# A change to a kernel

A Trainium2 kernel in Tile. Each change is traced through the code before it is run; then its result is given, and at the end why.

## The inputs

From the reference program:

~~~python
D_MODEL = 1024
BATCH = 1
SEQ = 256
DEPTH = 1
HEAD_DIM = 64
Q_BLOCK = 128
A_HEADS = 4
IDX_HEADS = 4
IDX_DIM = 32
DSA_TOPK = 256
B_HEADS = 4
N_NSA_KV = 6
CMP_BLOCK = 32
CMP_STRIDE = 16
CMP_HIDDEN = 256
SLC_BLOCK = 64
SLC_TOPN = 16
WINDOW = 512
FORCE_SCORE = 1e9
C_HEADS = 4
C_VDIM = 2 * HEAD_DIM
N_BUCKETS = 32
MAX_DISTANCE = 128
N_BIAS_HEADS = A_HEADS + B_HEADS + C_HEADS
N_EXPERTS = 32
TOP_K = 4
D_FF = D_MODEL
SWIGLU_LIMIT = 7.0
SWIGLU_ALPHA = 1.702
DN_ALPHA = (2 * DEPTH) ** 0.25
DN_BETA = (8 * DEPTH) ** -0.25
LN_EPS = 1e-5
A_W = A_HEADS * HEAD_DIM
B_W = B_HEADS * HEAD_DIM
C_W = C_HEADS * C_VDIM
IN_SIZES = (A_HEADS * HEAD_DIM, HEAD_DIM, HEAD_DIM,
            IDX_HEADS * IDX_DIM, IDX_DIM, IDX_HEADS,
            B_HEADS * HEAD_DIM, N_NSA_KV * HEAD_DIM, 3 * B_HEADS,
            C_HEADS * 2 * HEAD_DIM, C_HEADS * 2 * HEAD_DIM, C_W,
            3 * D_MODEL)
D_IN = sum(IN_SIZES)
kernel_name = "hybrid_dsa_nsa_diff_moe_deepnorm_adaln"
def setup_inputs(seed: int = 0) -> dict:
    key = jax.random.key(seed)
    ks = jax.random.split(key, 32)
    L, D = DEPTH, D_MODEL
    cmp_in = CMP_BLOCK * HEAD_DIM
    return {
        "x": _normal(ks[0], (BATCH, SEQ, D), 1.0),
        "c": _normal(ks[1], (BATCH, D), 1.0),
        "rel_bias": _normal(ks[2], (N_BUCKETS, N_BIAS_HEADS), 0.5),
        "mod_attn_w": _normal(ks[3], (L, D, 3 * D), 0.1 * D ** -0.5),
        "mod_attn_b": _normal(ks[4], (L, 3 * D), 0.02),
        "w_in": _normal(ks[5], (L, D, D_IN), D ** -0.5),
        "cmp_pos": _normal(ks[6], (L, 2, CMP_BLOCK, HEAD_DIM), 0.1),
        "cmp_w1": _normal(ks[7], (L, 2, cmp_in, CMP_HIDDEN), cmp_in ** -0.5),
        "cmp_w2": _normal(ks[8], (L, 2, CMP_HIDDEN, HEAD_DIM), CMP_HIDDEN ** -0.5),
        "diff_lambda": _normal(ks[9], (L, 4, HEAD_DIM), 0.1),
        "diff_norm_g": 1.0 + _normal(ks[10], (L, C_VDIM), 0.02),
        "w_branch_a": _normal(ks[11], (L, A_W, D), A_W ** -0.5),
        "w_branch_b": _normal(ks[12], (L, B_W, D), B_W ** -0.5),
        "w_branch_c": _normal(ks[13], (L, C_W, D), C_W ** -0.5),
        "w_out": _normal(ks[14], (L, D, D), DN_BETA * D ** -0.5),
        "ln1_g": 1.0 + _normal(ks[15], (L, D), 0.02),
        "ln1_b": _normal(ks[16], (L, D), 0.02),
        "mod_ffn_w": _normal(ks[17], (L, D, 3 * D), 0.1 * D ** -0.5),
        "mod_ffn_b": _normal(ks[18], (L, 3 * D), 0.02),
        "router_w": _normal(ks[19], (L, D, N_EXPERTS), D ** -0.5),
        "router_b": _normal(ks[20], (L, N_EXPERTS), 0.01),
        "exp_w_gu": _normal(ks[21], (L, N_EXPERTS, D, 2 * D_FF), D ** -0.5),
        "exp_b_gu": _normal(ks[22], (L, N_EXPERTS, 2 * D_FF), 0.02),
        "exp_w_down": _normal(ks[23], (L, N_EXPERTS, D_FF, D), DN_BETA * D_FF ** -0.5),
        "exp_b_down": _normal(ks[24], (L, N_EXPERTS, D), 0.02),
        "ln2_g": 1.0 + _normal(ks[25], (L, D), 0.02),
        "ln2_b": _normal(ks[26], (L, D), 0.02),
    }
def setup_inputs(seed=0):
    import zlib
    import numpy as np
    out = dict(_drawn_inputs(seed))
    spreads = {}
    factors = {'cmp_pos': 3.288,
     'diff_lambda': 5.356,
     'diff_norm_g': 6.158,
     'router_b': 4.155,
     'exp_b_gu': 8.0,
     'exp_b_down': 6.38,
     'ln2_g': 2.801,
     'ln2_b': 2.803}
    for name, (base, spread) in spreads.items():
        noise = np.random.default_rng([zlib.crc32(name.encode()), seed]).standard_normal(out[name].shape)
        drawn = base * np.exp(spread * noise) if base else spread * noise
        out[name] = __import__('jax').numpy.asarray(drawn.astype(out[name].dtype))
    for name, factor in factors.items():
        out[name] = (out[name] * factor).astype(out[name].dtype)
    return out
~~~

## The kernel

This version passes the check below. Parts that the changes do not touch are left out, as marked.

~~~python
import math
from contextlib import ExitStack
import numpy as np
import concourse.bass as bass
import concourse.tile as tile
from concourse import mybir
F32 = mybir.dt.float32
F32R = mybir.dt.float32r
I32 = mybir.dt.int32
AF = mybir.ActivationFunctionType
OP = mybir.AluOpType
AX = mybir.AxisListType
S = 256
D = 1024
NE = 32
LAM_INIT = 0.2
ALPHA = 2.0 ** 0.25
EPS = 1e-5
NEG = -1e30
TAKEN = -3e38
BIG = 1000.0
CAP = 128
HALF = 64
RAW_BUFS = 5
AHEAD = 4
CONSTS = {}
def _constants():
    p = np.arange(128)[:, None]
    j = np.arange(128)[None, :]
    parts = [
        ("ident", (p == j)),
        ("upper", (p < j)),
        ("ones", np.ones((128, 128))),
        ("fold", (p % 64 == np.arange(64)[None, :])),
        ("fold16", (p % 16 == np.arange(16)[None, :])),
        ("iota", np.where(j < CAP, j - BIG, 0.0) + 0 * p),
        ("iota_hi", j + CAP - BIG + 0 * p),
        ("iota_dup", j % 64 - BIG + 0 * p),
        ("diag", np.where(j <= p, 0.0, NEG)),
        ("cmp0", np.where(16 * np.arange(32)[None, :] + 31 <= p, 0.0, NEG)),
        ("cmp1", np.where((16 * np.arange(32)[None, :] + 31 <= p + 128) & (np.arange(32)[None, :] < 15), 0.0, NEG)),
        ("iota32", np.arange(32)[None, :] + 0 * p),
        ("key", 31 - np.arange(32)[None, :] + np.where(np.arange(32)[None, :] == 0, 1e6, 0) + 0 * p),
        ("id32", (p % 32 == np.arange(32)[None, :])),
        ("row", p),
    ]
    at, arrays = 0, []
    for name, a in parts:
        a = np.asarray(a, np.float32)
        CONSTS[name] = (at, a.shape[1])
        at += a.shape[1]
        arrays.append(a)
    return np.ascontiguousarray(np.concatenate(arrays, 1))
def _buckets():
    v = np.arange(384)
    d = 255 - v
    n = np.maximum(d, 0)
    nf = np.maximum(n, 1).astype(np.float32)
    large = 16 + (np.log(nf / np.float32(16)) / np.float32(math.log(8.0)) * np.float32(16)).astype(np.int32)
    b = np.where(n < 16, n, np.minimum(large, 31))
    one = np.zeros((33, 384), np.float32)
    one[b[d >= 0], v[d >= 0]] = 1.0
    one[32, d < 0] = NEG
    return one
class Stream:
    def __init__(self, nc, pool, ahead):
        self.nc, self.pool, self.ahead = nc, pool, ahead
        self.todo, self.highs, self.lows, self.parts, self.at = [], 0, 0, {}, {}
        self.extra = None
    def raw(self, ap, n=2048):
        r = self.pool.tile([128, 2048], F32, tag="raw", name="raw", bufs=RAW_BUFS)
        self.nc.sync.dma_start(out=r[:, :n], in_=ap)
        return r
    def tile(self, tag, half=None):
        if self.extra is not None and half % 7 < 3:
            return self.extra.tile([128, 1024], F32R, tag=tag + "2", name=tag, bufs=3)
        return self.pool.tile([128, 1024], F32R, tag=tag, name=tag, bufs=4)
    def add(self, key, get, n=2048):
        self.at[key] = len(self.todo)
        self.todo.append((key, get, n))
    def high(self, last):
        while self.highs <= min(last, 2 * len(self.todo) - 1):
            half = self.highs
            u, s = divmod(half, 2)
            key, get, n = self.todo[u]
            if s == 0:
                self.cur = self.raw(get(), n)
            m = n // 2
            src = self.cur[:, s * m:(s + 1) * m]
            hi = self.tile("hi", half)
            self.nc.scalar.activation(hi[:, :m], src, AF.Copy)
            self.parts[half] = [src, hi, None, m]
            self.highs += 1
    def low(self, last):
        while self.lows <= min(last, self.highs - 1):
            part = self.parts[self.lows]
            src, hi, _, m = part
            part[2] = self.tile("lo", self.lows)
            self.nc.vector.tensor_sub(part[2][:, :m], src, hi[:, :m].bitcast(F32))
            self.lows += 1
    def ensure(self, half):
        while self.lows <= min(half, 2 * len(self.todo) - 1):
            self.high(self.lows)
            self.low(self.lows)
    def use(self, key, s):
        h = 2 * self.at[key] + s
        if self.extra is None:
            self.ensure(h + self.ahead)
        _, hi, lo, m = self.parts.pop(h)
        return lambda a, w: (hi[:, a:a + w], lo[:, a:a + w])
def body(tc, A, taps=None):
    nc = tc.nc
    ctx = ExitStack()
    V, ACT, PE, POOL = nc.vector, nc.scalar, nc.tensor, nc.gpsimd
    with ctx:
        wp = ctx.enter_context(tc.tile_pool(name="w", bufs=1))
        cp = ctx.enter_context(tc.tile_pool(name="const", bufs=1))
        psp = ctx.enter_context(tc.tile_pool(name="ps", bufs=8, space=bass.MemoryType.PSUM))
        dp = ctx.enter_context(tc.tile_pool(name="dram", bufs=1, space=bass.MemoryType.DRAM))
        ctx.enter_context(tc.manual_schedule(engines={mybir.EngineType.PE, mybir.EngineType.SP, mybir.EngineType.Pool}))
        W = Stream(nc, wp, 3)
        def ps():
            return psp.tile([128, 512], F32, tag="b", name="b")
        def mm(out, x, w, start, stop, **kw):
            PE.matmul(out, x, w, start=start, stop=stop, skip_group_check=True, **kw)
        def mm3(out, w, xh, xl, start, stop):
            mm(out, w[0], xh, start, False)
            mm(out, w[1], xh, False, False)
            mm(out, w[0], xl, False, stop)
        def mm3b(out, xh, xl, w, start, stop):
            mm(out, xh, w[0], start, False)
            mm(out, xh, w[1], False, False)
            mm(out, xl, w[0], False, stop)
        cst = cp.tile([128, A["cst"].shape[1]], F32, name="cst")
        def C(name, rows=128):
            at, n = CONSTS[name]
            return cst[:rows, at:at + n]
        eps = cp.tile([128, 1], F32, name="eps")
        V.memset(eps, EPS)
        scol = cp.tile([128, 8], F32, name="scol")
        pp = cp.tile([128, 2, 64], F32, name="pp")
        cnt = cp.tile([128, 32], F32, name="cnt")
        def s8(shape, name, dt=F32):
            return cp.tile(shape, dt, tag="s8", name=name, bufs=6)
# ... lines 145 to 147 left out
        with p1:
            q = p1.enter_context(tc.tile_pool(name="p1", bufs=1))
            def s4(name, shape=(128, D)):
                return q.tile(list(shape), F32, tag="s4", name=name, bufs=8)
# ... lines 152 to 160 left out
            POOL.dma_start(out=mb, in_=A["moda_b"])
            crow = s4("crow")
            nc.sync.dma_start(out=crow, in_=A["crow"].partition_broadcast(128))
            xT = s8([128, 8, S], "xT")
            moda = {0: W.raw(A["moda"][0])}
            nc.sync.dma_start(out=xT[:, 0:2], in_=A["xT"][:, 0:2])
            wg1 = {0: W.raw(A["wg1"][0], 1504)}
            srow = s4("srow")
# ... lines 169 to 178 left out
            POOL.memset(tab, 1.0)
            def small_loads():
                nc.sync.dma_start(out=ccol, in_=A["ccol"])
                nc.sync.dma_start(out=cst, in_=A["cst"])
                nc.sync.dma_start(out=tab[0:32], in_=A["rel"])
                nc.sync.dma_start(out=onehot, in_=A["onehot"])
                nc.sync.dma_start(out=pos, in_=A["cpos"])
                for dup in range(2):
                    nc.sync.dma_start(out=w2[:, :, :, dup], in_=A["cw2"])
                nc.sync.dma_start(out=dl, in_=A["dlam"].partition_broadcast(128))
                nc.sync.dma_start(out=gC, in_=A["dnorm"].partition_broadcast(128))
                nc.sync.dma_start(out=rw, in_=A["rw"])
                nc.sync.dma_start(out=rb, in_=A["rb"].partition_broadcast(128))
# ... lines 192 to 194 left out
            hh = s8([128, 8, S], "hh", F32R)
            hl = s8([128, 8, S], "hl", F32R)
            g1 = [ps() for _ in range(7)]
            g1w = {}
            def g1_prepare(k):
                r = moda.pop(k) if k in moda else W.raw(A["moda"][k])
                w = wg1.pop(k) if k in wg1 else W.raw(A["wg1"][k], 1504)
                if k in (2, 4, 6):
                    nc.sync.dma_start(out=xT[:, k:k + 2], in_=A["xT"][:, k:k + 2])
                if k == 7:
                    small_loads()
                junk = s4("junk")
# ... lines 207 to 213 left out
                ACT.activation(hh[:, k], ht, AF.Copy)
                V.tensor_sub(hl[:, k], ht, hh[:, k].bitcast(F32))
                for half, pieces in enumerate((
# ... lines 217 to 221 left out
                )):
                    hi, lo = W.tile("hi"), W.tile("lo")
                    def view(t, a, b, how):
                        if how is None:
                            return t[:, a:b]
                        return t[:, a:b].rearrange(how, e=src.shape[-1], c=src.shape[1])
                    for a, b, src, how in pieces:
                        ACT.activation(view(hi, a, b, how), src, AF.Copy)
                    for a, b, src, how in pieces:
                        V.tensor_sub(view(lo, a, b, how), src, view(hi.bitcast(F32), a, b, how))
                    g1w[k, half] = (hi, lo)
            def g1_multiply(k):
                for half in range(2):
                    hi, lo = g1w.pop((k, half))
                    for n in range(7):
                        blk = 7 * half + n
# ... lines 238 to 248 left out
            W.add("u0", lambda: A["wu0"], 1664)
            for u in range(4):
                W.add(("c", u), lambda u=u: A["wck"][u] if u < 2 else A["wcv"][u - 2])
                W.add(("cmp", u), lambda u=u: A["cw1"][u // 2, u % 2])
            for u in range(12):
                W.add(("mg", u), lambda u=u: A["wmg"][u])
            for name, u in (("br", 0), ("br", 1), ("out", 0), ("br", 2), ("out", 1), ("br", 3), ("out", 2), ("out", 3)):
                W.add((name, u), lambda name=name, u=u: A["w" + name][u])
            W.ensure(2)
            qT = s8([128, 8, S], "qT")
            kT = s4("kT", (128, 3, S))
# ... lines 260 to 264 left out
            ACT.activation(ix[:, 0], g1[0][:, 0:256], AF.Copy)
            V.tensor_copy(ix[:, 1], g1[5][:, 0:256])
            ACT.activation(qT[:, 0], g1[0][:, 256:512], AF.Copy, scale=0.125)
            V.tensor_copy(kT[:, 0], g1[5][:, 256:512])
            V.tensor_scalar(qT[:, 7], g1[4][:, 0:256], 0.125, None, op0=OP.mult)
            ACT.activation(kvt[0:64, 0, 0:255], g1[4][0:64, 257:512], AF.Copy)
            ACT.activation(kvt[64:128, 1], g1[4][64:128, 256:512], AF.Copy)
            V.tensor_copy(kv[0:64, 0], g1[4][0:64, 256:512])
            V.tensor_copy(kv[64:128, 1, 0:255], g1[4][64:128, 257:512])
            POOL.dma_start(out=kv[64:128, 0, 0:255], in_=kvt[0:64, 0, 0:255])
            POOL.dma_start(out=kv[0:64, 1], in_=kvt[64:128, 1])
            ACT.activation(qT[:, 1:3], bank(1), AF.Copy, scale=0.125)
            V.tensor_copy(kT[:, 1:3], bank(6))
            ACT.activation(qT[:, 3:5], bank(2), AF.Copy, scale=0.125)
            ACT.activation(qT[:, 5:7], bank(3), AF.Copy, scale=0.125)
            vpad = s4("vpad", (128, 2, 448))
            POOL.memset(vpad, 0.0)
# ... lines 282 to 284 left out
            for s in range(2):
                w = W.use("u0", s)
# ... lines 287 to 297 left out
            POOL.dma_start(out=bd, in_=brow)
            POOL.dma_start(out=skew, in_=bd[:, None, :].to_broadcast([12, 128, 384]))
            src = skew[:]
            def bias_tile(f):
                t = s4("bias", (128, 4, 256))
                POOL.dma_start(out=t, in_=bass.AP(tensor=src.tensor, offset=src.offset + 127 + f * 4 * 128 * 384,
                                                  ap=[[383, 128], [128 * 384, 4], [1, 256]]))
                return t
            for i in range(2):
                ACT.activation(vpad[:, i, 0:384].rearrange("p (c e) -> p c e", c=3)[:, :, 64:128],
                               bb[i][:, 0:192].rearrange("p (c e) -> p c e", c=3), AF.Copy)
# ... lines 309 to 331 left out
            def take(rounds):
                for _ in range(rounds):
# ... lines 334 to 338 left out
            for j in range(2):
# ... lines 340 to 344 left out
                ACT.activation(bs[:, :, 0], blk, AF.Copy)
# ... lines 346 to 348 left out
            def compress(u):
                j, kh = divmod(u, 2)
                for s in range(2):
                    w = W.use(("cmp", u), s)
# ... lines 353 to 357 left out
            ckT = s4("ckT", (128, 4, S))
            bk = [ps(), ps()]
            cv = s4("cv", (128, 2, 512))
            for u in range(2):
                for s in range(2):
                    w = W.use(("c", u), s)
# ... lines 364 to 374 left out
            for u in range(2):
                for s in range(2):
                    w = W.use(("c", 2 + u), s)
                    if u == 0:
                        ACT.activation(ckT[:, 2 * s:2 * s + 2], bk[s].rearrange("p (a t) -> p a t", a=2), AF.Copy)
# ... lines 380 to 386 left out
            for i in range(2):
                ACT.activation(cv[:, i], bb[i], AF.Copy)
            hp = s2("hp", (32, 512))
            ACT.activation(hp, hb[:32], AF.Copy)
# ... lines 391 to 399 left out
            POOL.memset(hidv, 0.0)
            vc = s1("vc", (128, 2, 128))
            POOL.memset(vc, 0.0)
            Pc = s1("Pc", (128, 2, 4, 32))
            POOL.memset(Pc, 0.0)
# ... lines 405 to 454 left out
            def compressed_6():
# ... lines 456 to 458 left out
                ACT.activation(PcT, b[:, 0:256], AF.Copy)
            tg = {}
            tgx = s8([128, 4, 512], "tgx")
            gbank = {}
            def gate_half(u, s):
                w = W.use(("mg", u), s)
# ... lines 465 to 477 left out
            def mod_row(r0, bias_row, done):
                state = {}
                def half(n):
                    if n == 0:
                        state["a"] = s4("acc")
                        POOL.memset(state["a"], 0.0)
                        POOL.dma_start(out=state["a"][0:1, :], in_=A["rows"][bias_row:bias_row + 1])
                    if n % 2 == 0:
                        state["r"] = W.raw(A["modg"][r0 + n // 2])
# ... lines 487 to 493 left out
                return [lambda n=n: half(n) for n in range(8)] + [total]
            def row(i):
                t = s4("row")
                POOL.dma_start(out=t, in_=A["rows"][i].partition_broadcast(128))
                return t
            def g1h_done(b, c):
                if c.start == 0:
                    R["g1h"] = s4("g1h")
                V.tensor_scalar(R["g1h"][:, c], b, 1.0, 0.5, op0=OP.add, op1=OP.mult)
            def scale_done(b, c):
                if c.start == 0:
                    R["G2"], R["B2"], R["ln1g"], R["ln1b"] = s4("G2"), s4("B2"), row(4), row(5)
# ... lines 506 to 509 left out
            def gate2_done(b, c):
                if c.start == 0:
                    R["g2"] = s4("g2")
# ... lines 513 to 517 left out
            oh = s8([128, 8, S], "oh", F32R)
            ol = s8([128, 8, S], "ol", F32R)
# ... lines 520 to 533 left out
            class Map:
# ... lines 535 to 555 left out
                def factor(self):
                    for i, a in SIDES:
                        POOL.tensor_scalar(self.P[:, a], self.P[:, a], self.sm[:, i:i + 1], None, op0=OP.mult)
                def transposes(self):
# ... lines 560 to 563 left out
                    ACT.activation(self.PT, b[:, :384], AF.Copy)
            class PairMap(Map):
# ... lines 566 to 568 left out
                def factor(self):
                    if self.gate is not None:
                        V.tensor_mul(self.sm, self.sm, self.gate)
                    super().factor()
                def product(self):
# ... lines 574 to 578 left out
                    mm(o[:, 128:256], vpad[:, 1, a], self.PT[:, 256:384], False, self.last and self.gate is None)
                    if self.last and self.gate is not None:
                        mm(o[:, 0:256], vc[:, self.k - 2], PcT, False, True)
                def finish(self):
                    if self.last:
                        o = self.o["b"]
                        ACT.activation(oh[:, self.k], o[:, 0:256], AF.Copy)
# ... lines 586 to 613 left out
            def combine(h):
                cb = s15("cb")
                POOL.tensor_tensor(cb[:, LEFT], bias[0][:, h, 128:256], work[:, LEFT], OP.add)
                POOL.tensor_tensor(cb[:, RIGHT], bias[0][:, h, 0:256], work[:, RIGHT], OP.add)
# ... lines 618 to 647 left out
            for step in range(n_maps + 4):
                for f in before.get(step, []):
                    f()
                if pending is not None:
# ... lines 652 to 680 left out
            def rest(n):
                nonlocal pending
                for _ in range(n):
                    if pending is not None:
# ... lines 685 to 699 left out
            for i in range(2):
                b = ps()
                for h in range(4):
                    PE.transpose(b[:, h * 128:(h + 1) * 128], on[i][:, h * 128:(h + 1) * 128], C("ident"))
                b3 = b.rearrange("p (h t) -> p h t", h=4)
                t = slice(i * 128, (i + 1) * 128)
                ACT.activation(oh[:, 4:8, t], b3, AF.Copy)
                V.tensor_sub(ol[:, 4:8, t], b3, oh[:, 4:8, t].bitcast(F32))
            rest(len(halves))
            rest(1)
            for u in range(12):
                W.add((0, u), lambda u=u: A["wexp"][0, u])
            yb, mt = {}, {}
            def branches(dq):
                banks = [ps(), ps(), ps()]
                for s in range(2):
                    w = W.use(("br", dq), s)
                    for g, (k0, k1) in enumerate(((0, 2), (2, 4), (4, 8))):
                        for blk in range(2):
                            for k in range(max(k0, 4 * s), min(k1, 4 * s + 4)):
                                mm3(banks[g][:, blk * 256:blk * 256 + 256], w((k - 4 * s) * 256 + blk * 128, 128),
                                    oh[:, k], ol[:, k], k == k0 and blk == 0, k == k1 - 1)
                yb[dq] = banks
            def merge(dq):
                m = s2("m")
                for g in range(3):
                    t, b = tg[dq, g], yb[dq][g]
                    V.scalar_tensor_tensor(m if g == 0 else t, t, 1.0, b, op0=OP.add, op1=OP.mult)
                    if g:
                        V.tensor_add(m, m, t)
                mh = s2("mh", (128, 2, S), F32R)
                ml = s2("ml", (128, 2, S), F32R)
                m3 = m.rearrange("p (a t) -> p a t", a=2)
                ACT.activation(mh, m3, AF.Copy)
                V.tensor_sub(ml, m3, mh.bitcast(F32))
                mt[dq] = (mh, ml)
            yo = []
            def output(dq):
                if dq == 0:
                    yo.extend([[ps(), ps()], [ps(), ps()]])
                mh, ml = mt[dq]
                w = [W.use(("out", dq), s) for s in range(2)]
                for i in range(2):
                    t = slice(i * 128, (i + 1) * 128)
                    for n in range(2):
                        for k2 in range(2):
                            mm3b(yo[i][n], mh[:, k2, t], ml[:, k2, t], w[k2](n * 512, 512),
                                 dq == 0 and k2 == 0, dq == 3 and k2 == 1)
            branches(0)
            rest(2)
            merge(0)
            branches(1)
            rest(2)
            output(0)
            merge(1)
            for dq in range(2, 4):
                branches(dq)
                rest(2)
                output(dq - 1)
                merge(dq)
            rest(len(rowtasks))
# ... lines 761 to 769 stand in the diff
            ctx.enter_context(tc.manual_schedule(engines={mybir.EngineType.DVE, mybir.EngineType.Activation}))
# ... lines 771 to 785 stand in the diff
                V.tensor_mul(r[:, c], yo[i][n], R["g1h"][:, c])
                V.scalar_tensor_tensor(r[:, c], xr[i][:, c], ALPHA, r[:, c], op0=OP.mult, op1=OP.add)
                V.bn_stats(out=st[i][:, n * 6:n * 6 + 6], in_=r[:, c])
            def spread(i):
                V.bn_aggr(out=mv[i], in_=st[i])
                ACT.activation(rs[i][:, 0:1], mv[i][:, 1:2], AF.Sqrt, bias=eps[:])
            def norm(i):
                V.reciprocal(rs[i][:, 0:1], rs[i][:, 0:1])
                V.scalar_tensor_tensor(rs[i][:, 1:2], mv[i][:, 0:1], -1.0, rs[i][:, 0:1], op0=OP.mult, op1=OP.mult)
                for c in halves:
                    ACT.activation(xr[i][:, c], x1[:, i, c], AF.Identity, bias=rs[i][:, 1:2], scale=rs[i][:, 0:1])
            def modulate(i):
                V.tensor_mul(h2[:, i], xr[i], R["G2"])
                V.tensor_add(h2[:, i], h2[:, i], R["B2"])
            def turn_norm(i):
                for g in range(2):
                    b = ps()
                    for c in range(4):
                        PE.transpose(b[:, c * 128:(c + 1) * 128], xr[i][:, (4 * g + c) * 128:(4 * g + c + 1) * 128],
                                     C("ident"))
                    ACT.activation(xnT[:, 4 * g:4 * g + 4, i * 128:(i + 1) * 128],
                                   b.rearrange("p (c t) -> p c t", c=4), AF.Copy)
            def logits(i):
                for k in range(8):
                    mm(lgp[:, i * 32:i * 32 + 32], xnT[:, k, i * 128:(i + 1) * 128], rwg[:, k], False, k == 7)
            ACT.activation(rs[0], eps.to_broadcast([128, 2]), AF.Sqrt)
            add(0, 0)
            add(0, 1)
            spread(0)
            add(1, 0)
            norm(0)
            add(1, 1)
            spread(1)
            V.tensor_tensor(rwg, rw, cols[:, 0, :, None].to_broadcast([128, 8, 32]), OP.mult)
            V.tensor_add(rb, rb, lgp[:, 64:96])
            turn_norm(0)
# ... lines 822 to 832 stand in the diff
            v8 = sm("v8", (128, 2, 8))
            gt4, eq4, pre, mask = (sm(n, (128, 2, 32)) for n in ("gt4", "eq4", "pre", "mask"))
            left = sm("left", (128, 2))
            ex = sm("ex", (128, 2, 32))
            es = sm("es", (128, 2))
            V.tensor_tensor(lg, lgp[:, 0:64].rearrange("p (i e) -> p i e", i=2),
                            rb[:, None, :].to_broadcast([128, 2, 32]), OP.add)
            for i in range(2):
                V.max(out=v8[:, i], in_=lg[:, i])
            fourth = v8[:, :, 3:4].to_broadcast([128, 2, 32])
            V.tensor_tensor(ex, lg, v8[:, :, 0:1].to_broadcast([128, 2, 32]), OP.subtract)
            ACT.activation(ex, ex, AF.Exp)
            V.tensor_tensor(gt4, lg, fourth, OP.is_gt)
            V.tensor_tensor(eq4, lg, fourth, OP.is_equal)
            V.tensor_reduce(left, gt4, axis=AX.X, op=OP.add)
            V.tensor_scalar(left, left, -1.0, 4.0, op0=OP.mult, op1=OP.add)
            for i in range(2):
                V.tensor_tensor_scan(pre[:, i], eq4[:, i], eq4[:, i], 0.0, op0=OP.add, op1=OP.max)
            for i in range(2):
                V.scalar_tensor_tensor(pre[:, i], pre[:, i], left[:, i:i + 1], eq4[:, i], op0=OP.is_le, op1=OP.mult)
            V.tensor_add(mask, gt4, pre)
            b = ps()
            mm(b[:, 0:32], C("upper"), mask[:, 0], True, True)
            mm(b[:, 32:64], C("ones"), mask[:, 0], True, False)
            mm(b[:, 32:64], C("upper"), mask[:, 1], False, True)
            mm(b[:, 64:96], C("ones"), mask[:, 0], True, False)
            mm(b[:, 64:96], C("ones"), mask[:, 1], False, True)
            V.tensor_mul(ex, ex, mask)
            V.tensor_reduce(es, ex, axis=AX.X, op=OP.add)
            V.reciprocal(es, es)
            V.tensor_tensor(pp[:, :, 32:64], ex, es[:, :, None].to_broadcast([128, 2, 32]), OP.mult)
            V.scalar_tensor_tensor(pp[:, :, 0:32], b[:, 0:64].rearrange("p (i e) -> p i e", i=2), -BIG, mask,
                                   op0=OP.add, op1=OP.mult)
            V.tensor_copy(cnt, b[:, 64:96])
        mp = ctx.enter_context(tc.tile_pool(name="moe", bufs=1))
        W.extra = mp
        def t2k(name, bufs, dt=F32):
            return mp.tile([128, 512], dt, tag=name, name=name, bufs=bufs)
        def choose(sel, cols, iota, src, p, engine=POOL):
            for i in range(2):
                engine.tensor_scalar(sel[:, i, cols], C(iota), src[:, i, p:p + 1], None, op0=OP.is_equal)
        first, side, last, turn = {}, {}, {}, {}
        def at(table, t, f):
            table.setdefault(t, []).append(f)
        def run(table, t):
            for f in table.pop(t, []):
                f()
        class Group:
            def __init__(self, src, wide, narrow, iota="iota"):
                self.src, self.wide, self.narrow, self.iota = src, wide, narrow, iota
                self.cols = [p for p in (wide, narrow) if p is not None]
                self.X = None
            def choose(self, engine=POOL):
                w, n = self.wide is not None, self.narrow is not None
                self.X = self.X or (s8([128, 8, 256], "X0", F32R),
                                    mp.tile([128, 8, 128], F32R, tag="X1", name="X1", bufs=2))
                self.sel = mp.tile([128, 2, 256], F32R, tag="sel", name="sel", bufs=2)
                self.selT = mp.tile([128, 2, 256], F32R, tag="selT", name="selT", bufs=2)
                self.wsl = mp.tile([128, 2], F32, tag="wsl", name="wsl", bufs=2)
                if w:
                    choose(self.sel, slice(0, 128), self.iota, self.src, self.wide, engine)
                if n:
                    choose(self.sel, slice(128 * w, 128 * w + 128), "iota_dup", self.src, self.narrow)
            def gather(self, t, c2, s):
                tok = (tokh, tokl)[s]
                wide, narrow = self.wide is not None, self.narrow is not None
                width = 128 * wide + 64 * narrow
                b = ps()
                for c in range(2):
                    for i in range(2):
                        mm(b[:, c * width:(c + 1) * width], tok[:, i, (2 * c2 + c) * 128:(2 * c2 + c + 1) * 128],
                           self.sel[:, i, 0:width], i == 0, i == 1)
                bv = b[:, 0:2 * width].rearrange("p (c w) -> p c w", c=2)
                k = slice(2 * c2, 2 * c2 + 2)
                def out():
                    if s == 0:
                        a = 0 if wide else 128
                        ACT.activation(self.X[0][:, k, a:a + width], bv, AF.Copy)
                    else:
                        if wide:
                            ACT.activation(self.X[1][:, k, 0:128], bv[:, :, 0:128], AF.Copy)
                        if narrow:
                            V.tensor_copy(self.X[0][:, k, 192:256], bv[:, :, 128 * wide:])
                at(side, t + 2, out)
            def slots(self, t):
                n = len(self.cols)
                b = ps()
                for s in range(n):
                    for i in range(2):
                        PE.transpose(b[:, s * 256 + i * 128:s * 256 + i * 128 + 128],
                                     self.sel[:, i, s * 128:s * 128 + 128].bitcast(F32), C("ident"))
                at(side, t + 2, lambda: ACT.activation(
                    self.selT[:, 0:n], b[:, 0:n * 256].rearrange("p (s t) -> p s t", s=n), AF.Copy))
            def weights(self, t):
                n = len(self.cols)
                b = ps()
                for s, p in enumerate(self.cols):
                    for i in range(2):
                        mm(b[:, s:s + 1], self.sel[:, i, s * 128:s * 128 + 128].bitcast(F32),
                           self.src[:, i, 32 + p:33 + p], i == 0, i == 1)
                at(side, t + 2, lambda: V.tensor_scalar(self.wsl[:, 0:n], b[:, 0:n], 0.5, None, op0=OP.mult))
# ... lines 934 to 949 left out
        class Expert:
            def __init__(self, G, key, p, wide, bias, t0):
                self.G, self.key, self.wide, self.bias, self.t0 = G, key, wide, bias, t0
                self.slot = int(G.wide is not None and not wide)
                self.gm, self.th, self.act, self.fold, self.y = {}, {}, {}, {}, {}
            def step(self, h):
                u, s = divmod(h, 2)
                w = W.use((self.key, u), s)
                X, wide = self.G.X, self.wide
                if u < 8:
# ... lines 960 to 973 left out
                    if kh == 1 and s == 1:
                        mm(b, self.bias, bgu[:, c * 512:(c + 1) * 512], False, True)
# ... lines 976 to 1004 left out
            def wide_part(self, f, up, b):
                t = self.t0 + 8 * f + 4 * up + 4
                if not up:
                    return self.gate(f, b, 512, t)
                at(side, t, lambda: self.up(f, b, 512))
                def turned():
                    z = ps()
                    for j in range(4):
                        PE.transpose(z[:, j * 128:(j + 1) * 128], self.gm[f][:, j * 128:(j + 1) * 128], C("ident"))
                    ah, al = self.act[f] = t2k("ah", 3, F32R), t2k("al", 2, F32R)
                    at(first, t + 2, lambda: ACT.activation(ah, z, AF.Copy))
                    at(last, t + 2, lambda: V.tensor_sub(al, z, ah.bitcast(F32)))
                at(turn, t + 1, turned)
            def narrow_part(self, f, up, b):
                t = self.t0 + 8 * f + 4 * up + 4
                gu = t2k("gu", 2)
                at(first if f and up else side, t, lambda: ACT.activation(gu, b, AF.Copy))
                def folded():
                    if not up:
                        self.fold[f] = ps()
                    for j in range(4):
                        mm(self.fold[f][:, up * 256 + j * 64:up * 256 + j * 64 + 64], gu[:, j * 128:(j + 1) * 128],
                           C("fold"), True, True)
                    if not up:
                        self.gate(f, self.fold[f][:, 0:256], 256, t + 2)
                early = 1 if f and up else 0
                at(turn, t + 1 - early, folded)
                if not up:
                    return
                ah = t2k("ah", 3, F32R)
                self.act[f] = (ah, None)
                a3 = ah.rearrange("p (c s) -> p c s", c=4)
                def low():
                    g3 = self.gm[f][:, 0:256].rearrange("p (c s) -> p c s", c=4)
                    V.tensor_sub(a3[:, :, 64:128], g3, a3[:, :, 0:64].bitcast(F32))
                def high():
                    g3 = self.gm[f][:, 0:256].rearrange("p (c s) -> p c s", c=4)
                    ACT.activation(a3[:, :, 0:64], g3, AF.Copy)
                at(side, t + 2 - early, lambda: self.up(f, self.fold[f][:, 256:512], 256))
                at(first, t + 3 - early, high)
                at(last, t + 3 - early, low)
            def leave(self, n):
                y, t = self.y[n], self.t0 + 22 + 2 * n
                wsl = self.G.wsl[:, self.slot:self.slot + 1]
                yh, yl = t2k("yh", 2, F32R), t2k("yl", 2, F32R)
                at(side, t, lambda: ACT.activation(yh, y, AF.Copy, scale=wsl))
                at(side, t + 1, lambda: V.scalar_tensor_tensor(yl, y, wsl, yh.bitcast(F32), op0=OP.mult,
                                                               op1=OP.subtract))
                def scatter():
                    for i in range(2):
                        for yy in (yh, yl):
                            mm(acc[i][n], self.G.selT[:, self.slot, i * 128:(i + 1) * 128], yy, False, False)
                at(turn, t + 1, scatter)
        def sweep(experts, total, base):
            for t in range(total + 2):
                run(first, t)
                W.high(base + t + AHEAD + 1)
                run(side, t)
                W.low(base + t + AHEAD)
                run(last, t)
                if t < total:
                    experts[t // 24].step(t % 24)
# ... lines 1067 to 1072 stand in the diff
                for i in range(2):
                    mm(b[:, c * 128:(c + 1) * 128], h2[:, i, (4 * g + c) * 128:(4 * g + c + 1) * 128],
                       G0.sel[:, i, 0:128].bitcast(F32), i == 0, i == 1)
            b3, k = b.rearrange("p (c w) -> p c w", c=4), slice(4 * g, 4 * g + 4)
            ACT.activation(G0.X[0][:, k, 0:128], b3, AF.Copy)
            V.tensor_sub(G0.X[1][:, k], b3, G0.X[0][:, k, 0:128].bitcast(F32))
        tokh = s8([128, 2, D], "tokh", F32R)
        tokl = s8([128, 2, D], "tokl", F32R)
        key = mp.tile([128, 32], F32, name="key")
        kj = mp.tile([128, 32], F32, name="kj")
        kcol = mp.tile([128, 2], F32, name="kcol")
        perm = mp.tile([128, 32], F32, name="perm")
        permr = mp.tile([128, 2, 32], F32R, name="permr")
        one0 = mp.tile([128, 1], F32R, name="one0")
        order = mp.tile([1, 33], I32, name="order")
        ppT = mp.tile([64, S], F32, name="ppT")
        pq = mp.tile([128, 2, 64], F32, name="pq")
        bdn = mp.tile([64, D], F32, tag="gacc", name="bdn")
        V.tensor_copy(one0, C("id32")[:, 0:1])
        POOL.dma_start(out=bdn[32:64, 0:D], in_=A["bdn"])
        for i in range(2):
            at(last, 1 + i, lambda i=i: ACT.activation(tokh[:, i], h2[:, i], AF.Copy))
            at(last, 2 + i, lambda i=i: V.tensor_sub(tokl[:, i], h2[:, i], tokh[:, i].bitcast(F32)))
        at(turn, 7, lambda: G0.slots(7))
        at(turn, 9, lambda: G0.weights(9))
        def sort_1():
            V.scalar_tensor_tensor(key, cnt, 32.0, C("key"), op0=OP.mult, op1=OP.add)
            V.scalar_tensor_tensor(kj, key, 1.0, C("id32"), op0=OP.mult, op1=OP.mult, accum_out=kcol[:, 0:1])
            V.scalar_tensor_tensor(kj, key, kcol[:, 0:1], C("ones")[:, 0:32], op0=OP.is_gt, op1=OP.mult,
                                   accum_out=kcol[:, 1:2])
            V.tensor_scalar(perm, C("iota32"), kcol[:, 1:2], None, op0=OP.is_equal)
            V.tensor_copy(permr[:, 0], perm)
            V.tensor_scalar(permr[:, 1], perm, 0.5, None, op0=OP.mult)
            V.tensor_reduce(order[:, 32:33], cnt[0:1, :], axis=AX.X, op=OP.max)
        def sort_2():
            b = ps()
            mm(b[0:1, 0:32], C("row", 32), perm[0:32], True, True)
            z = ps()
            for i in range(2):
                PE.transpose(z[:64, i * 128:(i + 1) * 128], pp[:, i], C("ident"))
            def out():
                V.tensor_copy(order[:, 0:32], b[0:1, 0:32])
                ACT.activation(ppT, z[:64, 0:256], AF.Copy)
            at(side, 1, out)
        def sort_3():
            for s in range(2):
                b = ps()
                rows = slice(32 * s, 32 * s + 32)
                for i in range(2):
                    mm(b[:, i * 32:i * 32 + 32], ppT[rows, i * 128:(i + 1) * 128], perm[rows], True, True,
                       tile_position=(32 * s, 0))
                at(side, 3, lambda s=s, b=b: V.tensor_copy(pq[:, :, 32 * s:32 * s + 32],
                                                           b[:, 0:64].rearrange("p (i e) -> p i e", i=2)))
        def sort_4():
            acc.extend([[ps(), ps()], [ps(), ps()]])
            for i in range(2):
                for n in range(2):
                    mm(acc[i][n], ppT[32:64, i * 128:(i + 1) * 128], bdn[32:64, n * 512:(n + 1) * 512], True, False,
                       tile_position=(32, 0))
        at(side, 0, sort_1)
        at(turn, 0, sort_2)
        at(turn, 2, sort_3)
# ... lines 1135 to 1137 left out
        def add_units(key, p):
            state = {}
            def get(u):
                if "r" not in state:
                    state["r"] = rank_of(p)
                return A["wexp"][bass.ds(state["r"], 1), u].rearrange("a p c -> p (a c)")
            for u in range(12):
                W.add((key, u), lambda u=u: get(u))
        groups = [G0] + [Group(pq, a, a + 15) for a in range(1, 16)] + [Group(pq, None, 31)]
        places = [(G0, 0, True)]
        for G in groups[1:]:
            if G.wide is not None:
                places.append((G, G.wide, True))
            if G.narrow is not None:
# ... lines 1152 to 1166 left out
        sweep(experts, 24 * len(experts), 2 * W.at[0, 0])
        lnr = s8([128, 2048], "lnr")
        lng, lnb = lnr[:, :D], lnr[:, D:]
        nc.sync.dma_start(out=lng, in_=A["rows"][6].partition_broadcast(128))
        nc.sync.dma_start(out=lnb, in_=A["rows"][7].partition_broadcast(128))
        g2 = mp.tile([128, D], F32, tag="gacc", name="g2")
        nc.sync.dma_start(out=g2, in_=g2d.partition_broadcast(128))
        most = nc.values_load(order[0:1, 32:33], min_val=0, max_val=S)
        with tc.If(most > CAP):
            for p in range(8):
# ... lines 1177 to 1181 left out
                sweep([more], 24, 2 * W.at[("more", p), 0])
        rr = [W.pool.tile([128, 2048], F32, tag="raw", name="raw", bufs=RAW_BUFS)[:, :D] for _ in range(2)]
        st, mv, rs = ([mp.tile([128, w], F32, tag=t, name=t, bufs=2) for _ in range(2)]
# ... lines 1185 to 1200 left out
        for c in halves:
            r = rr[0][:, c]
            ACT.activation(r, r, AF.Identity, bias=rs[0][:, 1:2], scale=rs[0][:, 0:1])
            POOL.tensor_tensor(r, r, lng[:, c], OP.mult)
            POOL.tensor_tensor(r, r, lnb[:, c], OP.add)
# ... lines 1206 to 1208 left out
        for n, c in enumerate(halves):
# ... lines 1210 to 1212 left out
            nc.sync.dma_start(out=A["out"][0][:, c], in_=rr[0][:, c])
            nc.scalar.dma_start(out=A["out"][1][:, c], in_=r)
def layouts(inp):
# ... lines 1216 to 1233 left out
    at = np.cumsum([0, 256, 64, 64, 128, 32, 4, 256, 384, 12, 512, 512, 512, 3072])
# ... lines 1235 to 1256 left out
    o["bgu"] = c(f["exp_b_gu"][0].reshape(32, 2, 512, 2).transpose(0, 1, 3, 2).reshape(32, 2048))
# ... lines 1258 to 1277 left out
~~~

## The check

Each version is built for the chip and then run in the instruction-level simulator with its race detector on. The run must end, and the outputs must be finite and agree with the reference within bounds. A version can fail by a data race, a semaphore race, a deadlock, NaN or inf, wrong values, a read of memory that it has not written, or a refusal by the build. The simulator fills memory that was never written with NaN and refuses most reads of bytes that still belong to an earlier tile. Tile gives a tile its slot at its first write; tiles of one tag take their slots in the order in which the code first writes them, while other ready work may be reordered; a deadlock over slots is found when the kernel is built.

## Change 1, to the kernel above

~~~diff
--- before.py
+++ after.py
@@ -761,9 +761,18 @@
             lgp = ps()
             cols = sm("cols", (128, 2, 8))
             rwg = s1("rwg", (128, 8, 32))
+            bgr = s8([64, 2048], "bgr")
+            bgu = s8([64, 2048], "bgu", F32R)
+            for s in range(2):
+                POOL.dma_start(out=bgr[32 * s:32 * s + 32, :], in_=A["bgu"])
+            ACT.activation(bgu, bgr, AF.Copy)
+            xr = [s4("xr") for _ in range(2)]
+            for i in range(2):
+                POOL.dma_start(out=xr[i], in_=A["x"][i])
             for n, t in enumerate((R["G2"], R["B2"])):
                 POOL.dma_start(out=modd[n:n + 1], in_=t[0:1])
             POOL.dma_start(out=cols, in_=modd.rearrange("n (k p) -> p n k", p=128))
+            W.ahead = 1
             output(3)
             for k in range(8):
                 mm(lgp[:, 64:96], cols[:, 1, k:k + 1].to_broadcast([128, 128]), rw[:, k], k == 0, k == 7)
@@ -771,15 +780,8 @@
             xnT = s8([128, 8, S], "xnT")
             h2 = s8([128, 2, D], "h2")
             x1 = s8([128, 2, D], "x1")
-            bgr = s8([64, 2048], "bgr")
-            bgu = s8([64, 2048], "bgu", F32R)
             lg = sm("lg", (128, 2, 32))
-            xr = [s4("xr") for _ in range(2)]
             st, mv, rs = ([sm(f"{n}{i}", (128, w)) for i in range(2)] for n, w in (("st", 12), ("mv", 2), ("rs", 2)))
-            for i in range(2):
-                POOL.dma_start(out=xr[i], in_=A["x"][i])
-            for s in range(2):
-                POOL.dma_start(out=bgr[32 * s:32 * s + 32, :], in_=A["bgu"])
             halves = (slice(0, 512), slice(512, 1024))
             def add(i, n):
                 r, c = x1[:, i], halves[n]
@@ -822,11 +824,11 @@
             norm(1)
             modulate(0)
             logits(0)
-            ACT.activation(bgu, bgr, AF.Copy)
             turn_norm(1)
             logits(1)
             modulate(1)
             V.tensor_sub(bgu[32:64], bgr[32:64], bgu[32:64].bitcast(F32))
+            W.ensure(2 * W.at[0, 0] + 1)
             for i in range(2):
                 POOL.tensor_tensor(x1[:, i], xr[i], R["ln1g"], OP.mult)
                 POOL.tensor_tensor(x1[:, i], x1[:, i], R["ln1b"], OP.add)
@@ -1067,6 +1069,8 @@
                 run(turn, t)
         G0 = Group(pp, 0, None)
         G0.choose(V)
+        W.high(2 * W.at[0, 0] + 4)
+        W.low(2 * W.at[0, 0] + 4)
         for g in range(2):
             b = ps()
             for c in range(4):
~~~

### Trace

1. The diff, in order.
   - Hunk 1: bgr and bgu (tag s8, 6 slots), their DMAs and the ACT copy, and the xr pair (tag s4, 8 slots) with its DMAs move ahead of the modd stores; `W.ahead = 1` precedes `output(3)`.
   - Hunk 2 removes the old copies of those lines.
   - Hunk 3 drops the later bgu copy and adds `W.ensure(2 * W.at[0, 0] + 1)`.
   - Hunk 4 adds W.high and W.low to half 2·at+4, after `G0.choose(V)` and before the h2 gathers. Tags raw, hi and lo are involved.

2. Is bgu written before use, and legally? Both DMAs fill rows 0:32 and 32:64 of bgr. `ACT.activation(bgu, bgr, AF.Copy)` then writes all 64 rows, and the retained `V.tensor_sub(bgu[32:64], ...)` comes later. Operands and engines are unchanged. Tile tracks these dependencies, so the earlier position loses none.

3. Can s8 hold the earlier pair? Printed s8 tiles before it are xT, hh, hl, qT, tgx, oh, ol. Still needed after `branches(3)` at most: tgx, oh, ol, by work already emitted. bgr and bgu make five. xnT, h2 and x1 follow as oh, ol and tgx retire; their last users (branches, merges) stand earlier. No cycle is visible there.

4. Can s4 hold xr earlier? Between the new and old places no s4 tile is created; the G2 and B2 stores only read. G2 and B2 live on to modulate in both versions, so the demand for slots is the same.

5. What does `W.ahead = 1` do? The printed adds number u0 = 0, c/cmp = 1 to 8, mg = 9 to 20, br/out = 21 to 28, with out 3 at 28, so (0,0) is unit 29 and base = 58. Lines 238 to 248 and other gaps are unseen; the count rests on the printed adds. `use(("out",3),1)` has h = 57. Formerly it ensured 60; now it ensures 58. The new ensure then adds 59. Four hi slots hold 56, 57, 58, 59; the first two go free after `output(3)`, which is complete in PE order earlier. No trouble here.

6. Where do halves 60 to 62 of hunk 4 go? `W.extra = mp` is already set, so `if self.extra is not None and half % 7 < 3` decides. 60 % 7 = 4, 61 % 7 = 5, 62 % 7 = 6: none goes to hi2. All three take tag "hi" of the w pool, `bufs=4`. With 58 and 59 that asks for five: 58, 59, 60, 61 fill the four slots, and 62 needs one of them back.

7. Who frees 58? Its readers are `low` (the subtraction) and the matmuls of `experts[0].step(0)`, the only place that calls `W.use` on half 58. So the ACT write of hi[62] waits for PE's step(0).

8. Can step(0) run by then? The outer `ctx.enter_context(tc.manual_schedule(engines={DVE, Activation}))` is still open, so ACT stays in code order. The statements after W.high on ACT include `ACT.activation(G0.X[0][:, k, 0:128], b3, AF.Copy)`, the writes that fill X0. Step(0) begins with `X, wide = self.G.X`; its matmul lines 960 to 973 are left out, but X is the gathered activation that the weights multiply. Thus ACT at hi[62] waits for PE step(0), step(0) waits for X0, and X0 is queued behind hi[62] on ACT.

9. Does the earlier code meet the same fifth tile? There 58 to 60 were held before the sweep; at t=0, `W.high(base + 5)` made 61, 62 and 63. hi[62] waited for step(0) as well, but X0 had been written earlier on ACT and hi/lo 58 too, so step(0) could run. 63 % 7 = 0 goes to hi2. The numbering therefore agrees with a passing version, and only the position of hi[62] against X0 closes the cycle.

10. Remaining places: the raw tag needs units 29, 30, 31 among five slots, so loads do not stop it. The lo tag has the same count: lo[62] on DVE also lacks a slot, ahead of the `V.tensor_sub(G0.X[1]...)`, a second cycle of the same kind.

11. Forecast: the slot cycle holds on every schedule, since ACT and DVE are in code order and no other tile of tag "hi" can come free. It should be met while the kernel is built, as a deadlock over slots. What could spoil this is an unseen `W.add` that shifts base modulo 7.

Verdict before the run: it deadlocks (chance of passing: 5 in 100).

### Result

The version deadlocked.

~~~text
DeadlockException: Deadlock detected!
Tile hi_3118 (needed by I-3119, InstActivation from kernel.py::91) is waiting for a slot of tag 'hi' (without tag= or offset=, a tile's tag is its name) of pool 'w' (bufs=4); all of that tag's slots are held by hi_2882, hi_3057, hi_3112, hi_3114.
Tile raw_3327 (needed by I-3328, InstDMACopy from kernel.py::72) is waiting for a slot of tag 'raw' (without tag= or offset=, a tile's tag is its name) of pool 'w' (bufs=5); all of that tag's slots are held by raw_3116, raw_3183, raw_3216, raw_3264, raw_3292.
If the tiles on a line above must be live at the same time, raise bufs= for their tag or give some of them another tag.
  line 1278, in kernel: with _tile.TileContext(nc) as tc:
~~~

## Trying a fix

Steps 6 to 8 found it: hi_3118, just after raw_3116, is half 62; holders hi_2882, hi_3057, hi_3112 and hi_3114 are 58 to 61. Step 10's `lo` limit agrees. The repair caps both new calls at half 61, keeping prefetch before the gathers; raw_3327 is merely a later queued load.

~~~diff
--- before.py
+++ after.py
@@ -1070,6 +1070,6 @@
         G0 = Group(pp, 0, None)
         G0.choose(V)
-        W.high(2 * W.at[0, 0] + 4)
-        W.low(2 * W.at[0, 0] + 4)
+        W.high(2 * W.at[0, 0] + 3)
+        W.low(2 * W.at[0, 0] + 3)
         for g in range(2):
             b = ps()
~~~

Halves 58 to 61 exactly fill the four `hi` and four `lo` slots, and no wait on step(0) precedes X0 or X1. The sweep at t = 0 then asks for halves 62 and 63 after the gathers, as in the passing version. Only units 29 and 30 need `raw` slots before it. The remaining risk is an `s8` or `s4` lifetime in left-out lines, or a wrong value that the deadlock hid; both look unlikely. Chance of passing: 91 in 100.

The patched version passed the check.

The patched version passed, which confirms that a cap at half 61 removes the slot deadlock; it was not run on a chip. The patch cures the fault for the check without adding order. It gives up one early part: half 62, with the load of unit 31, waits for the sweep again, while halves 60 and 61 stay ahead of the gathers. No run tested the change's other hunks alone.

## Why change 1 failed

The deciding rule is slot exhaustion on engines kept in code order: a tile may not ask for a slot whose release needs a later instruction of the same engine. It comes from `bufs=4` in `Stream.tile`, the still open `manual_schedule` for DVE and Activation, and the build's message. Before the change, `sweep` made the fifth tile only after the writes of `G0.X[0]` and `G0.X[1]` had been issued.

On a chip. The build stops while the instructions are being ordered, so no program exists and nothing reaches a chip.

The trace in hindsight. The forecast was right, by the true cause. Steps 6 to 8 decided it, and they hold. The message bears out the tags of step 6: the new calls made two tiles of tag `hi` and wait on a third, so no unseen `W.add` of the kind that step 11 feared moved one of them to `hi2`. Step 10's second cycle on `lo` follows from the code, but the message does not name it, and the patched version lowers both calls, so no run separates the two. Step 8 leaned on left-out matmul lines for the use of X; the runs agree with it.

To carry over. When a prefetch is moved ahead of code on an in-order engine, list which tag each new tile takes, count the live tiles against `bufs`, and check that no slot that a new tile has to wait for is released only by work that needs a later instruction of that same engine.
